# A change to a kernel

A Trainium2 kernel in raw Bass. Each change is traced through the code before it is run; then its result is given, and at the end why.

## The inputs

From the reference program:

~~~python
D_MODEL = 1024
BATCH = 1
SEQ = 256
DEPTH = 2
N_A_LAYERS = DEPTH // 2
N_B_LAYERS = DEPTH - N_A_LAYERS
CHUNK = 128
GMLP_WIDTH = 2 * D_MODEL
GMLP_GROUPS = 16
GMLP_GROUP_DIM = GMLP_WIDTH // GMLP_GROUPS
N_HEADS = 16
HEAD_DIM = D_MODEL // N_HEADS
Q_BLOCK = 128
FFN_HIDDEN = -(-8 * D_MODEL // (3 * 256)) * 256
EPS = 1e-6
CHUNK_2 = 64
HEAD_DIM_2 = 64
ROPE_THETA = 10000.0
D_FF = 2816
DSA_Q_BLOCK = 32
A_HEADS = D_MODEL // (4 * HEAD_DIM_2)
A_VDIM = 2 * HEAD_DIM_2
B_HEADS = D_MODEL // (2 * HEAD_DIM_2)
IDX_HEADS = 8
IDX_DIM = 32
TOPK_MAX = 256
C_HEADS = D_MODEL // HEAD_DIM_2
C_LEFT_CHUNKS = 8
MAX_REL = 256
REL_TABLE = MAX_REL + CHUNK_2
MIX_WIDTH = A_HEADS * A_VDIM + B_HEADS * HEAD_DIM_2
EVEN_SIZES = (2 * A_HEADS * HEAD_DIM_2, 2 * A_HEADS * HEAD_DIM_2, A_HEADS * A_VDIM,
              B_HEADS * HEAD_DIM_2, B_HEADS * HEAD_DIM_2, B_HEADS * HEAD_DIM_2,
              IDX_HEADS * IDX_DIM, IDX_DIM, IDX_HEADS)
EVEN_PROJ = sum(EVEN_SIZES)
def setup_inputs(seed=0):
    out = dict(first_inputs(seed))
    for name, value in second_inputs(seed + 1).items():
        if name != "x":
            out[name + "_2"] = value
    return out
def setup_inputs(seed=0):
    import zlib
    import numpy as np
    out = dict(_drawn_inputs(seed))
    spreads = {}
    factors = {'a_b_in': 5.176,
     'a_ln_g': 4.747,
     'a_ln_b': 52.954,
     'kv_ada_b': 2.995,
     'k_norm_g': 4.038,
     'b_q_norm_g': 3.518,
     'even_subln_2': 60.931,
     'odd_rel_bias_2': 5.204,
     'norm_g_2': 2.816}
    for name, (base, spread) in spreads.items():
        noise = np.random.default_rng([zlib.crc32(name.encode()), seed]).standard_normal(out[name].shape)
        drawn = base * np.exp(spread * noise) if base else spread * noise
        out[name] = __import__('jax').numpy.asarray(drawn.astype(out[name].dtype))
    for name, factor in factors.items():
        out[name] = (out[name] * factor).astype(out[name].dtype)
    return out
~~~

## The kernel

This version passes the check below. Parts that the changes do not touch are left out, as marked.

~~~python
from contextlib import ExitStack
import numpy as np
import concourse.bass as bass
from concourse import mybir
F32 = mybir.dt.float32
F32R = mybir.dt.float32r
ALU = mybir.AluOpType
ACT = mybir.ActivationFunctionType
AX_X = mybir.AxisListType.X
D = 1024
T = 256
F = 2816
# ... lines 13 to 17 left out
NRAW, NW = 7, 4
# ... lines 19 to 22 left out
    def add(name, src, lead, kt, groups, first=0):
        out.append((name, kt, [[(src, lead, g)] if isinstance(g, list) else g for g in groups], first))
# ... lines 25 to 27 left out
        (gs, g0), (us, u0) = gate, up
# ... lines 29 to 77 left out
def stream():
    main = []
    for name, kt, groups, first in projections():
        for gi, parts in enumerate(groups, first):
            parts = list(parts)
            for k0, k in k_pieces(kt) if width(parts) > 128 else [(0, kt)]:
                main.append(("mm", parts, k0, k, width(parts), (name, gi)))
    def piece(src, lead, c, at):
        return ("ada", [(src, lead, cols(256 * c, 256))], 0, 8, 256, at + c)
    ada = [piece("ada_w", (0,), c, 0) for c in range(24)]
    ada += [piece("kv_ada_w", (), c, 48) for c in range(8)]
# ... lines 89 to 95 stand in the diff
        for (a0, b0), (a1, b1) in zip(marks, marks[1:]):
            if a0 <= i < a1 and given < b0 + -(-(i + 1 - a0) * (b1 - b0) // (a1 - a0)):
                items.append(ada.pop(0))
                given += 1
    assert not ada
    items.append(("rows", [("x", (0,), cols(0, 1024))], 0, 2, 1024, "x"))
    items += [("rows", [("norm_g_2", (l,), cols(0, 1024))], 0, 1, 48, ("gains", l)) for l in range(2)]
    out, off = [], 0
    for kind, parts, k0, k, n, tag in items:
        out.append((kind, off, parts, k0, k, n, tag))
# ... lines 106 to 120 left out
def constants():
# ... lines 122 to 128 left out
    def rope(d):
        inv = np.float32(10000.0) ** (-np.arange(0, d, 2, dtype=np.float32) / np.float32(d))
        ang = np.arange(T, dtype=np.float32)[None, :] * inv.astype(np.float32)[:, None]
        rows = p % (d // 2)
# ... lines 133 to 149 left out
NORMS = {"a_out": dict(hv=1, early=True, halve=False), "dn0": dict(hv=2, early=True, halve=False),
# ... lines 151 to 171 left out
    def wait_ge(self, signal, key):
        v = signal.value(key, self.counting)
        if v > self.seen.get(id(signal), 0):
            self.seen[id(signal)] = v
            self.e.wait_ge(signal.sem, v)
    def then_inc(self, ins, signal, key):
        signal.n += 1
        signal.at[key] = signal.n
        ins.then_inc(signal.sem, 1)
class Ring:
    def __init__(self, bufs):
        self.bufs, self.turn, self.place, self.ends, self.before = bufs, 0, {}, {}, {}
    def begin(self, key, end):
        i = self.turn % len(self.bufs)
        self.turn += 1
        self.place[key] = i
        before = self.before[key] = self.ends.get(i)
        self.ends[i] = end
        return self.bufs[i], before
    def of(self, key):
        return self.bufs[self.place.get(key, 0)]
# ... lines 193 to 195 left out
        self.turn, self.ends = 0, {}
def build(nc, c_d, w_d, col_d, cst_d, x_d, row_d, bs_d, ws_d, rel_d, out_d):
    ctx = ExitStack()
    with ctx:
        signals = []
        def signal(name):
            signals.append(Signal(ctx.enter_context(nc.semaphore("s_" + name))))
# ... lines 203 to 205 left out
        ctx.enter_context(nc.sbuf_tensor("arena", [128, total // 4], F32))
# ... lines 207 to 259 left out
        PT = Ring([place(f"PT{i}", [128, T], F32, side + 10240 + 1024 * i) for i in range(4)])
        st = place("st", [128, 64, 4], F32, side + 14336)
        qT = place("qT", [128, 8, T], F32, big)
        kT = place("kT", [128, 8, T], F32, big + 8192)
# ... lines 264 to 267 left out
        dL = place("dL", [128, T], F32, big + 33792)
        lf = [place(f"lf{i}", [128, T], F32, big + 34816 + 1024 * i) for i in range(3)]
        dR = place("dR", [128, 4, T], F32, big + 38912)
# ... lines 271 to 292 left out
        def colat(name, i=0):
            return col[:, COL[name] + i:COL[name] + i + 1]
# ... lines 295 to 309 left out
        def inputs_of(name):
            if name in PRE:
                return der[:, DER[name], :], modcols(PRE[name][3])
            return pcols("norm_g", PLAIN[name]), None
# ... lines 314 to 328 left out
        qg = small[:, 62:63]
# ... lines 330 to 335 left out
        pairs = Ring([Pair(0), Pair(1), Pair(2)])
        fillp = Ring([Pair(0)])
        misc = Ring([bank[6], bank[7]])
        s_r, t_r, o_r = Ring([bank[2], bank[3]]), Ring([bank[4], bank[5]]), Ring([bank[6], bank[7]])
        rings = [ta, tb, Sb, Pb, PT, rl, pairs, fillp, misc, s_r, t_r, o_r]
        every, _ = stream()
        items = [it for it in every if it[0] != "rows"]
        row_off = {it[6]: it[1] for it in every if it[0] == "rows"}
        pieces = [i for i, it in enumerate(items) if it[0] == "mm"]
        order = {i: j for j, i in enumerate(pieces)}
# ... lines 346 to 355 left out
        s_sc, s_tr, s_pv = signal("scores"), signal("turned"), signal("values")
        s_hi, s_lo = signal("x_hi"), signal("x_lo")
        s_cact, s_sq, s_root, s_bias = signal("cact"), signal("squares"), signal("root"), signal("half_sums")
        s_gate, s_sideact = signal("gate"), signal("side_act")
        s_exp, s_pt = signal("exp"), signal("turned_copied")
        s_rs, s_mod, s_x, s_y = signal("rs"), signal("mod"), signal("x_new"), signal("y_scaled")
        s_prod, s_side = signal("product"), signal("side_dve")
# ... lines 363 to 369 left out
        def units(kind):
            out = []
            if kind == "even":
                for h in range(4):
                    for qb in range(2):
                        subs = [(aq[r, h, 128 * qb:128 * qb + 128], ak[r, h, 0:128 * (qb + 1)])
                                for r in (slice(0, 64), slice(64, 128))]
                        out.append(dict(u=len(out), h=h, tile=h, qb=qb, nk=128 * (qb + 1), rows=slice(0, 128), subs=subs,
# ... lines 378 to 385 stand in the diff
                                    subs=[(qq[r, h // 2, 128 * qb:128 * qb + 128], kk[r, h // 2, 0:nk])],
                                    kind={"fox": "f", "even": "b", "odd": "o"}[kind],
                                    last=h % 2 == 1 and qb == 1, first=h % 2 == 0 and qb == 0))
            return out
        class Fill:
            def __init__(self, steps):
                self.steps, self.done = steps, set()
            def step(self):
# ... lines 394 to 399 left out
            def until(self, name):
                while name not in self.done:
                    assert self.step(), name
            def finish(self):
                while self.step():
                    pass
# ... lines 406 to 442 stand in the diff
            if hv in (1, 2, 5) and c:
                return s_hi, ("h", hv, 7, m)
            return s_y, ("hf", hv, m, c)
        def bank_of(name, g, m):
            ring = fillp if g == 0 and name in ("o", "even_out", "odd_out") else pairs
            return ring.of((name, g)).rows[:, m, :]
        def tensor_program(e):
            q = Queue(e)
            def mm(out, lhsT, rhs, start, stop):
                return e.matmul(out, lhsT, rhs, start=start, stop=stop, skip_group_check=True)
# ... lines 453 to 457 left out
            def group(name, gi, src, end, ring=pairs, between=None):
                js = of_group[(name, gi)]
                pair, before = ring.begin((name, gi), end)
                hi, lo, key = src
                for j in js:
                    if between and j == js[1]:
                        between()
                    w_h, w_l, k0, kt, n = weights(j)
                    nm = n // 128
                    def product(m, k, w, xx, fresh, stop=False):
                        return mm(pair.tiles[:, m, :], w[:, k, m * 128:(m + 1) * 128], xx[:, k0 + k, :],
                                  fresh and j == js[0] and k == 0 and m % 2 == 0, stop)
                    def ready(s, k):
                        for half in range(2):
                            q.wait_ge(s, key(k0 + k, half))
                    if before and j == js[0]:
                        q.wait_ge(*before)
                    q.wait_ge(s_wh, j)
                    if j == js[-1]:
                        for m in range(nm):
                            for k in range(kt):
                                ready(s_hi, k)
                                product(m, k, w_h, hi, True)
                                ready(s_lo, k)
                                product(m, k, w_h, lo, False)
                                q.wait_ge(s_wl, j)
                                ins = product(m, k, w_l, hi, False, k == kt - 1)
                            if m == nm - 1:
                                q.then_inc(ins, s_mm, (name, gi, "end"))
                                s_mm.at["piece", j] = s_mm.n
                            yield
                    else:
                        for k in range(kt):
                            ready(s_hi, k)
                            for m in range(nm):
                                product(m, k, w_h, hi, True)
                            q.wait_ge(s_wl, j)
                            for m in range(nm):
                                product(m, k, w_l, hi, False)
                            ready(s_lo, k)
                            for m in range(nm):
                                ins = product(m, k, w_h, lo, False)
                            if k == kt - 1:
                                q.then_inc(ins, s_mm, ("piece", j))
                            yield
            def row_products(name, gi, j, k, m, src, ring):
# ... lines 504 to 514 left out
                q.wait_ge(s_lo, key(at, m))
# ... lines 516 to 523 left out
            def first_rows(name, gi, m, src):
# ... lines 525 to 536 left out
                for j in js:
                    w_h, w_l, k0, kt, n = weights(j)
                    out = pairs.of((name, gi)).rows[:, m, 0:n]
                    for k in range(kt):
                        q.wait_ge(s_lo, key(k0 + k, m))
# ... lines 542 to 548 left out
            def row_begin(name, gi, end, ring=pairs):
                pair, before = ring.begin((name, gi), end)
# ... lines 551 to 574 left out
            def rows(*args, **kw):
# ... lines 576 to 593 left out
            def stats(name):
                b, before = misc.begin(("stat", name), (s_root, name))
                q.wait_ge(s_set, "ones")
                for i in range(8):
                    q.wait_ge(s_sq, (name, i))
                    sq = ta.of(("sq", name, i // 4))[:, i % 4, :]
                    q.then_inc(mm(b[:, 0:T], ones, sq, i == 0, i == 7), s_stat, (name, i))
            def turn_h(hv, m, c, src, ready):
# ... lines 602 to 604 left out
                q.wait_ge(*ready)
# ... lines 606 to 609 left out
            def turning(name, m, c):
                def work():
                    o = NORMS[name]
                    if o["early"]:
                        turn_h(o["hv"], m, c, xs, (s_x, ("xs", name, m, c)))
                    else:
                        turn_h(o["hv"] or 14, m, c, x, (s_x, (name, m, c)))
                return work
            def tail(name, src):
                js = of_group[(name, 1)][-2:]
                n = sum(items[pieces[j]][4] for j in js)
                first, then = (2 * n, 2 * n + 1) if NORMS[name]["early"] else (n + 5, n + 6)
# ... lines 622 to 696 left out
                small_tiles(key, ring, C("bd64"), ta.of((key,)), lambda n: (2 * n, 2 * n + 1), (s_root, key))
            def rope(key, kind, nt, ring):
                q.wait_ge(s_sq, (key,))
# ... lines 700 to 718 stand in the diff
                        q.wait_ge(*before)
                    q.wait_ge(s_nrm, (kind, u["u"]))
                    p = Pb.of((kind, u["u"], 0))
                    for kb in range(u["qb"] + 1):
# ... lines 723 to 745 stand in the diff
                head_norm("q1", t_r)
                yield "second"
                yield from group("gate1", 0, h(3), (s_gate, ("gate", 1)), fillp)
                yield "own"
                steps = row_group("o", 0, h(4), (s_y, ("o", 0, 1)), fillp)
# ... lines 751 to 756 left out
            def even_fill():
                for g in range(2):
                    yield from group("bqk", g, h(7), (s_sq, (("rope", "bqk", g),)), fillp)
                    yield
# ... lines 761 to 767 stand in the diff
                    b, before = t_r.begin(("oa", n), (s_root, ("oa", n)))
                    q.wait_ge(*before)
# ... lines 770 to 775 left out
                steps = row_group("even_out", 0, h(8), (s_y, ("even_out", 0, 1)), fillp)
# ... lines 777 to 782 left out
            def odd_fill():
# ... lines 784 to 791 left out
                steps = row_group("odd_out", 0, h(12), (s_y, ("odd_out", 0, 1)), fillp)
                for _ in range(4):
                    next(steps)
                    yield
# ... lines 796 to 808 stand in the diff
            rows("a_v", 0, h(0), (s_side, ("a_v", 0)))
            rows("a_v", 1, h(0), (s_side, ("a_v", 1)))
# ... lines 811 to 843 left out
            whole("kv_k", 0, h(2), (s_side, ("qk", "kv_k0")), between=lambda: turn_again(0))
            whole("kv_k", 1, h(2), (s_side, ("qk", "kv_k1")), between=first_norm)
            row_begin("kv_v", 1, (s_sideact, ("vv", 1)))
# ... lines 847 to 853 stand in the diff
                      lambda u: [(s_side, ("qk", "q" if u["u"] < 16 else "q1")), (s_side, "dR")], True)
            end_attention("fox")
            fill.finish()
            pairs.ends[0] = fillp.ends.pop(0, pairs.ends[0])
# ... lines 858 to 861 left out
            q.then_inc(mm(b[:, 0:2], ones[0:64, :], prod, True, True), s_aux, "lam")
# ... lines 863 to 879 left out
            for qb in (1, 0):
                nk = 128 * (qb + 1)
                for jj in (0, 1):
                    used = [pairs.begin(("ix", qb, jj, n), (s_sideact, ("rl", qb, 4 * jj + 2 * n + 1))) for n in range(2)]
                    for j in range(4):
                        p, before = used[j // 2]
                        q.wait_ge(*before)
                        r = slice(32 * j, 32 * j + 32)
# ... lines 888 to 894 stand in the diff
                      if u["kind"] == "a" else
                      ((lambda kb: bv[:, kb, 64 * u["h"]:64 * u["h"] + 64]), [(s_sideact, ("v", "bv", 1))]),
                      lambda u: [(s_side, ("rope", "aqk", 1))] if u["kind"] == "a" else [(s_side, ("rope", "bqk", 1))])
            end_attention("even")
# ... lines 899 to 903 left out
            ffn(4, "dn3")
            head("dn4", "ov", 0, (s_sideact, ("v", "ov0", 1)))
# ... lines 906 to 912 stand in the diff
            attention("odd", units("odd"), fill, odd_rate, ODD_NEEDS,
                      lambda u: ((lambda kb: ov[:, kb, 64 * u["h"]:64 * u["h"] + 64]), [(s_sideact, ("v", "ov%d" % (u["u"] // 16), 1))]),
# ... lines 915 to 923 left out
        class Ahead:
# ... lines 925 to 936 left out
            def quarter(self):
# ... lines 938 to 941 left out
                    return
                self.make(i, self.part, 4)
                self.part = (self.part + 1) % 4
                self.item += self.part == 0
            def nibble(self):
                i = self.item
                if i < len(items) and (items[i][0] == "ada" or order[i] - NW < self.used):
                    self.quarter()
            def group(self, name, gi, between=None, ahead=NW, upto=None):
                for n, j in enumerate(of_group[(name, gi)][:upto]):
                    if between and n == 1:
                        between()
                    self.upto(j + (ahead if n == 0 else NW) - 1)
                    self.used = j + 1
            def tail(self, name):
                self.upto(of_group[(name, 1)][-1] + 2)
            def steps(self, name, gi, mode):
# ... lines 959 to 967 left out
        def scalar_program(e):
            q = Queue(e)
            def make(i, part, parts):
# ... lines 971 to 975 left out
                q.wait_ge(s_raw[i % NRAW], i // NRAW)
                if j >= NW:
                    q.wait_ge(s_mm, ("piece", j - NW))
                q.then_inc(e.activation(wh[j % NW][:, c], raw[i % NRAW][:, c], ACT.Copy), s_wh, (j, part))
# ... lines 980 to 1083 left out
            def gain_row(name, before):
                for c in range(2):
# ... lines 1086 to 1088 left out
                    q.then_inc(e.activation(gain[:, 512 * c:512 * c + 512], misc.of(("row", name, c))[:, :], ACT.Copy),
# ... lines 1090 to 1101 left out
            def ffn(f, name, before=None):
                t, dn = str(f), "dn" + str(f)
                scaled = not NORMS[name]["early"]
                for i in range(6):
# ... lines 1106 to 1112 left out
                    _, free = ta.begin(("gu", f, i), (s_prod, ("hid", f, i, 1)))
# ... lines 1114 to 1116 left out
                    for m in range(2):
# ... lines 1118 to 1122 left out
                        q.then_inc(e.activation(a[:, m, 0:128 * nt], pairs.of(gate).rows[:, m, 0:128 * nt], ACT.Silu, **kw),
# ... lines 1124 to 1128 left out
            def head_squares(key, ring=pairs):
                _, before = ta.begin((key,), (s_aux, (key, 1)))
# ... lines 1131 to 1146 left out
            def rope_copy(name, gi, end, ring=pairs):
                key = ("rope", name, gi)
                _, before = ta.begin((key,), end)
# ... lines 1150 to 1152 left out
            def scaled_rows(key, dst, name, gi, rc, ring=pairs):
                for n in range(2):
                    q.wait_ge(s_mm, (name, gi, n))
                    q.wait_ge(s_rs, (rc, "x", n))
                    q.then_inc(e.activation(dst[:, n, :], ring.of((name, gi)).rows[:, n, :], ACT.Copy, scale=sums(rc, n, RX)),
# ... lines 1158 to 1162 left out
            def attention(kind, us, fill, rate, needs, split):
                later = []
                def exps(u):
                    for s in range(len(u["subs"])):
# ... lines 1167 to 1171 left out
                        k, nk = st_row(kind, u, s), u["nk"]
                        q.then_inc(e.activation(pb[:, 0:nk], Sb.of(key)[:, 0:nk], ACT.Exp, scale=-1.0, bias=st[:, k, 0:1],
                                                accum_out=st[:, k, 1:2]), s_exp, key)
                def turn(u):
# ... lines 1176 to 1180 left out
                    q.then_inc(e.activation(pt[:, 0:u["nk"]], t_r.of((kind, "t", u["u"]))[:, 0:u["nk"]], ACT.Copy), s_pt, key)
                def values(u):
                    if u["last"]:
# ... lines 1184 to 1190 stand in the diff
                q.then_inc(e.activation(hh[:, tile, :], src, ACT.Copy), s_hi, ("h", hv, tile, 1))
                s_hi.at["h", hv, tile, 0] = s_hi.n
            def split_own(kind, hv, src):
                def steps(u):
# ... lines 1195 to 1206 left out
            def out_steps(name):
                steps = ahead.steps(name, 0, "N")
# ... lines 1209 to 1225 left out
            def even_fill():
                for g in range(2):
                    yield from ahead.steps("bqk", g, "T")
                    rope_copy("bqk", g, (s_side, ("rope", "bqk", g)), fillp)
# ... lines 1230 to 1236 stand in the diff
                q.wait_ge(s_side, ("even", "o", 3))
                q.then_inc(e.activation(a[:, :, :], oa[:, :, :], ACT.Square), s_sq, ("oa",))
                yield
                head_roots("oa", t_r, 1.0 / 128)
# ... lines 1241 to 1299 left out
            def values(key, name, gi, dst):
                for m in range(2):
                    q.wait_ge(s_mm, (name, gi, m))
                    q.then_inc(e.activation(dst[:, m, :], pairs.of((name, gi)).rows[:, m, :], ACT.Copy), s_sideact, (key, m))
                s_sideact.at[key] = s_sideact.n
# ... lines 1305 to 1327 left out
            fill = Fill(fox_fill())
# ... lines 1329 to 1332 left out
            q.then_inc(e.activation(el, misc.of("lam")[:, 0:2], ACT.Exp), s_sideact, "lam")
# ... lines 1334 to 1347 left out
            for qb in (1, 0):
                nk = 128 * (qb + 1)
                for j in range(8):
# ... lines 1351 to 1355 left out
                    q.then_inc(e.activation(s[:, 0:nk], p.rows[:, j % 2, 0:nk], ACT.Relu), s_sideact, ("rl", qb, j))
            ahead.group("bv", 0)
            scaled_rows("bv", bv, "bv", 0, "dn2")
            fill = Fill(even_fill())
# ... lines 1360 to 1371 left out
            fill = Fill(odd_fill())
# ... lines 1373 to 1381 left out
        def vector_program(e):
# ... lines 1383 to 1387 left out
            def make(i, part, parts):
                r = raw[i % NRAW]
                if items[i][0] == "ada":
                    c = items[i][6]
                    q.wait_ge(s_raw[i % NRAW], i // NRAW)
# ... lines 1393 to 1407 left out
                q.then_inc(tt(low[i % NRAW][:, c], r[:, c], wh[j % NW][:, c], ALU.subtract), s_wl, (j, part))
# ... lines 1409 to 1415 left out
            def first_h_of(j, acols, ready):
                q.wait_ge(s_rs, "x0")
                q.wait_ge(*ready)
# ... lines 1419 to 1449 left out
            def h_parts(hv, m, acols, shift):
                for c in range(2):
                    q.wait_ge(s_aux, ("hT", hv, m, c))
                    if c == 0 and hv != 3 and last_hf[0]:
                        q.wait_ge(*last_hf[0])
                    k = slice(4 * c, 4 * c + 4)
                    b = misc.of(("hT", hv, m, c))[:, :].rearrange("p (c t) -> p c t", c=4)
                    o = h3[:, m, k, :] if hv == 3 else hf[:, k, :]
                    key = ("hf", hv, m, c)
                    if shift is None:
                        q.then_inc(tt(o, b, along(acols[:, k]), ALU.mult), s_y, key)
                    else:
                        q.then_inc(tt(o, b, along(acols[:, k]), ALU.mult), s_side, key)
                        q.wait_ge(s_side, key)
                        q.then_inc(tt(o, o, along(shift[:, k]), ALU.add), s_y, key)
                if hv != 3:
                    lo_parts(hv, m)
            def lo_parts(hv, m):
                for c in range(2):
# ... lines 1469 to 1472 left out
                    q.then_inc(tt(hl[:, k, t], o, hh[:, k, t], ALU.subtract), s_lo, ("h", hv, 4 * c, m))
# ... lines 1474 to 1485 left out
            def modulated(name):
                src, i, scale, shift = PRE[name]
                scaled(name, pcols(src, i), scale, True)
                q.wait_ge(s_side, ("der", name))
                q.wait_ge(s_mod, ("sec", shift))
# ... lines 1491 to 1555 left out
            def rs_row(name):
                q.wait_ge(s_aux, ("rs", name))
                q.then_inc(e.tensor_copy(rsx[:, :], misc.of(("rs", name))[:, 0:T]), s_side, ("rs", name))
            def hid_lo(hv, i):
                nt = 4 if i < 5 else 2
                for m in range(2):
# ... lines 1562 to 1564 left out
                    q.then_inc(tt(hidl[:, f, t], b, hidh[:, f, t], ALU.subtract), s_lo, ("hid", hv, i, m))
# ... lines 1566 to 1599 left out
            def head_scale(key, gcol, dst, ring=pairs):
                name, gi = (key[:-1], int(key[-1])) if key[:4] == "kv_k" else (key, 0)
                q.wait_ge(s_sideact, ("hn", key))
                q.then_inc(stt(dst, ring.of((name, gi)).tiles, gcol, tb.of((key,))[:, :, :], ALU.mult, ALU.mult), s_side, ("qk", key))
            def head_begin(key):
                tb.begin((key,), (s_side, ("qk", key)))
# ... lines 1606 to 1622 left out
            def attention(kind, us, fill, rate, needs, mask, split):
                later = []
                def scores(u):
                    for s in range(len(u["subs"])):
                        key, nk = (kind, u["u"], s), u["nk"]
                        sb_, before = Sb.begin(key, (s_exp, key))
                        if before:
                            q.wait_ge(*before)
                        k = st_row(kind, u, s)
                        q.wait_ge(s_sc, key)
                        m, after = mask(u)
                        for w in after:
                            q.wait_ge(*w)
                        b = s_r.of((kind, "s", u["u"], s))
                        if m is None:
                            ins = e.tensor_scalar(sb_[:, 0:nk], b[:, 0:nk], -1.0, None, ALU.mult, ALU.min, accum_out=st[:, k, 0:1])
                        else:
                            ins = e.tensor_tensor_reduce(sb_[:, 0:nk], b[:, 0:nk], m, -1.0, 3.4e38, ALU.add, ALU.min, st[:, k, 0:1])
                        q.then_inc(ins, s_red, key)
                def normalise(u):
                    key, nk = (kind, u["u"]), u["nk"]
# ... lines 1644 to 1651 left out
                    else:
# ... lines 1653 to 1655 left out
                        q.then_inc(e.tensor_scalar(p1[:, 0:nk], p1[:, 0:nk], st[:, ks[1], 2:3], nlam, ALU.mult, ALU.mult),
                                   s_side, (*key, "p1"))
                        q.wait_ge(s_side, (*key, "p1"))
                        ins = stt(p0[:, 0:nk], p0[:, 0:nk], st[:, ks[0], 2:3], p1[:, 0:nk], ALU.mult, ALU.add)
                    q.then_inc(ins, s_nrm, key)
                def values(u):
                    if u["last"]:
# ... lines 1663 to 1669 stand in the diff
                s_lo.at["h", hv, tile, 0] = s_lo.n
            def split_fox(u):
                tile = u["tile"]
                yield
                q.wait_ge(s_pv, ("fox", u["u"]))
                q.wait_ge(s_gate, ("gate", tile // 4))
                q.then_inc(tt(gT[:, tile, :], o_r.of(("fox", "o", tile))[:, 0:T], gT[:, tile, :], ALU.mult), s_side, ("fox", "o", tile))
# ... lines 1677 to 1680 left out
            def split_even(u):
                tile = u["tile"]
                b = o_r.of(("even", "o", tile))
                yield
                if tile < 4:
                    q.wait_ge(s_pv, ("even", u["u"]))
                    q.then_inc(e.tensor_copy(oa[:, tile, :], b[:, 0:T]), s_side, ("even", "o", tile))
# ... lines 1688 to 1690 left out
            def split_odd(u):
                tile = u["tile"]
                yield
                q.wait_ge(s_pv, ("odd", u["u"]))
                q.then_inc(e.tensor_copy(oq[:, tile, :], o_r.of(("odd", "o", tile))[:, 0:T]), s_side, ("odd", "o", tile))
# ... lines 1696 to 1699 left out
            def out_steps(name):
                steps = ahead.steps(name, 0, "N")
# ... lines 1702 to 1718 left out
            def top64(qb):
                nk = 128 * (qb + 1)
# ... lines 1721 to 1729 left out
            def even_fill():
                for g, dst, scale in ((0, bq, 0.125), (1, bk, 1.0)):
                    steps = ahead.steps("bqk", g, "T")
# ... lines 1733 to 1741 left out
                for qb in range(2):
                    nk = 128 * (qb + 1)
                    o = sel[:, qb, 0:nk]
                    q.wait_ge(s_side, top[0])
                    q.then_inc(e.tensor_scalar(o, sc[:, qb, 0:nk], -3.15e38, BIG, ALU.is_lt, ALU.mult), s_side, ("gone", qb))
# ... lines 1747 to 1753 stand in the diff
                yield
                q.wait_ge(s_sideact, ("hn", "oa"))
                q.wait_ge(s_side, "sub8")
# ... lines 1757 to 1759 left out
                q.then_inc(tt(hl[:, 0:4, :], oa[:, :, :], hh[:, 0:4, :], ALU.subtract), s_lo, ("h", 8, 0, 0))
# ... lines 1761 to 1816 left out
            for g in range(4):
# ... lines 1818 to 1823 left out
                q.then_inc(tt(s[:, :, :].rearrange("p (a b) t -> p a (b t)", a=2), pairs.of(("a_v", g)).rows,
# ... lines 1825 to 1853 left out
            for g in range(4):
# ... lines 1855 to 1862 left out
                q.then_inc(tt(hidl[:, 4 * g:4 * g + 4, :], s[:, :, :], hidh[:, 4 * g:4 * g + 4, :], ALU.subtract), s_lo, ("hid", 0, g, 0))
# ... lines 1864 to 1870 left out
            boundary("dn0")
            ahead.group("kv_v", 0)
# ... lines 1873 to 1878 stand in the diff
            q.wait_ge(s_side, "lf2")
            q.then_inc(e.tensor_tensor_scan(dT[:, :], ones[:, 0:1].to_broadcast([128, T]), lf[2][:, :], 0.0, ALU.mult, ALU.add),
                       s_side, "dT")
            q.wait_ge(s_side, "dT")
            fc = C("forget")
            e.tensor_scalar(dL[:, :], dT[:, :], fc[:, 0:1], fc[:, 1:2], ALU.mult, ALU.add)
# ... lines 1885 to 1901 stand in the diff
            lo_parts(3, 1)
            ahead.group("q", 0)
            head_begin("q")
            ahead.group("gate", 0, between=lambda: head_scale("q", qg, qT[:, 0:4, :]))
            diagonal("o", pcols("post_mix_g", 1), 8)
            fill = Fill(fox_fill())
# ... lines 1908 to 1911 left out
            q.then_inc(e.tensor_scalar(sub8, colat("subln"), 1.0 - LAMBDA_INIT, None, ALU.mult), s_side, "sub8")
# ... lines 1913 to 1929 left out
            def idx_rest():
                rope("idx", 0, "32", 3, ix[:, :, :], 1.0)
                q.wait_ge(s_aux, "iw")
                for n in range(2):
                    q.then_inc(e.tensor_scalar(iw[:, n, :], misc.of("iw")[:, 128 * n:128 * n + 8], sums("dn2", n, RX), 0.0625,
# ... lines 1935 to 1938 left out
            for qb in (1, 0):
                nk = 128 * (qb + 1)
# ... lines 1941 to 1955 left out
            fill = Fill(even_fill())
# ... lines 1957 to 1975 left out
            fill = Fill(odd_fill())
# ... lines 1977 to 1986 left out
        def sync_program(e):
# ... lines 1988 to 1991 left out
            for i, (kind, off, parts, k0, kt, n, tag) in enumerate(items):
                if i >= NRAW:
                    q.wait_ge(*taken(i - NRAW))
                src = w_d[off:off + 128 * kt * n].rearrange("(p f) -> p f", p=128)
                e.dma_start(raw[i % NRAW][:, 0:kt * n], src).then_inc(s_raw[i % NRAW].sem, 16)
# ... lines 1997 to 2004 left out
        def pool_program(e):
# ... lines 2006 to 2009 left out
            q.wait_ge(s_raw[NRAW - 1], 0)
# ... lines 2011 to 2046 left out
        def _(e):
            tensor_program(e)
        @block.scalar
        def _(e):
            scalar_program(e)
        @block.vector
        def _(e):
            vector_program(e)
        @block.gpsimd
        def _(e):
            pool_program(e)
        @block.sync
        def _(e):
            sync_program(e)
def pack_stream(inputs):
    items, total = stream()
    out = np.empty((total,), np.float32)
    for kind, off, parts, k0, kt, n, tag in items:
# ... lines 2065 to 2094 left out
        "k_norm": c(np.tile(inputs["k_norm_g"], 2)), "b_f": c(np.tile(f16, 8)),
# ... lines 2096 to 2121 left out
~~~

## The check

Each version is built for the chip and then run in the instruction-level simulator with its race detector on. The run must end, and the outputs must be finite and agree with the reference within bounds. A version can fail by a data race, a semaphore race, a deadlock, NaN or inf, wrong values, a read of memory that it has not written, or a refusal by the build. The simulator fills memory that was never written with NaN and refuses most reads of bytes that still belong to an earlier tile.

## Change 1, to the kernel above

~~~diff
--- before.py
+++ after.py
@@ -89,7 +89,7 @@
     ada += [piece("ada_w", (1,), c, 24) for c in range(24)]
     items = [ada[4], ada[0], ada[5], ada[1], main[0], ada[6], ada[2], ada[7], ada[3], main[1]]
     ada, main = ada[8:], main[2:]
-    marks = [(0, 0), (4, 0), (18, 12), (26, 12), (52, 32), (60, 32), (73, 44), (82, 44), (92, 48)]
+    marks = [(0, 0), (4, 0), (18, 12), (26, 12), (46, 28), (54, 36), (70, 36), (74, 44), (82, 44), (92, 48)]
     given = 0
     for i, m in enumerate(main):
         items.append(m)
@@ -378,8 +378,8 @@
                                         kind="a", last=qb == 1, first=qb == 0))
             qq, kk, heads = {"fox": (qT, kT, 16), "even": (bq, bk, 8), "odd": (oq, ok, 16)}[kind]
             t0 = len(out) // 2
-            for h in range(heads):
-                for qb in range(2):
+            for pair in range(heads // 2):
+                for qb, h in ((qb, h) for qb in range(2) for h in (2 * pair, 2 * pair + 1)):
                     r = slice(64 * (h % 2), 64 * (h % 2) + 64)
                     nk = 128 * (qb + 1)
                     out.append(dict(u=len(out), h=h, tile=t0 + h // 2, qb=qb, nk=nk, rows=r,
@@ -406,37 +406,51 @@
         def st_row(kind, u, s):
             n = u["u"] if kind != "even" else 2 * u["u"] + s if u["u"] < 8 else 8 + u["u"]
             return n + {"fox": 0, "even": 32, "odd": 0}[kind]
+        def by_pairs(us):
+            out = []
+            for u in us:
+                if out and len(u["subs"]) == 1 and len(out[-1]) == 1 and len(out[-1][0]["subs"]) == 1:
+                    out[-1].append(u)
+                else:
+                    out.append([u])
+            return out
         def attend(us, stages, fill, rate, needs, later, nibble=lambda: None):
-            for i in range(len(us) + 5):
+            steps = by_pairs(us)
+            for i in range(len(steps) + 4):
                 for g in later[:]:
                     if next(g, "end") == "end":
                         later.remove(g)
-                for lag, name in ((4, "turn"), (5, "values"), (2, "normalise"), (1, "exps"), (0, "scores")):
-                    if 0 <= i - lag < len(us):
-                        u = us[i - lag]
+                for lag, name in ((3, "turn"), (4, "values"), (2, "normalise"), (1, "exps"), (0, "scores")):
+                    if 0 <= i - lag < len(steps):
                         for at_u, at_lag, what in needs:
-                            if u["u"] >= at_u and lag == at_lag:
+                            if steps[i - lag][0]["u"] >= at_u and lag == at_lag:
                                 fill.until(what)
                         if name in stages:
-                            stages[name](u)
+                            stages[name](steps[i - lag])
                 for _ in range(rate(i)):
                     nibble()
                     if not fill.step():
                         break
                 nibble()
+                nibble()
             for g in later[:]:
                 for _ in g:
                     pass
             later.clear()
-        FOX_NEEDS = [(16, 0, "second"), (16, 5, "own")]
+        def each(work):
+            def all_of(step):
+                for u in step:
+                    work(u)
+            return all_of
+        FOX_NEEDS = [(16, 0, "second"), (16, 4, "own")]
         EVEN_NEEDS = [(8, 0, "b")]
-        ODD_NEEDS = [(16, 0, "second"), (16, 5, "own")]
+        ODD_NEEDS = [(16, 0, "second"), (16, 4, "own")]
         def fox_rate(i):
-            return i % 5 < 4
+            return 2 if i < 5 else 1
         def even_rate(i):
             return 3 if i < 9 else 1
         def odd_rate(i):
-            return 1
+            return 2 if i < 7 else 1
         def hf_done(hv, m, c):
             if hv == 14 and c:
                 return s_sideact, ("out", m)
@@ -700,19 +714,26 @@
                 small_tiles(key, ring, C("rot" + kind), ta.of((key,)),
                             lambda n: tuple(range(2 * n, min(nt, 2 * n + 2))), (s_side, key))
             def attention(kind, us, fill, rate, needs, vt, ready, extra=False):
-                def scores(u):
-                    for what in ready(u):
+                def scores(step):
+                    for what in ready(step[0]):
                         q.wait_ge(*what)
-                    for s, (l, r) in enumerate(u["subs"]):
+                    subs = [(u, s) for u in step for s in range(len(u["subs"]))]
+                    for u, s in subs:
                         b, before = s_r.begin((kind, "s", u["u"], s), (s_red, (kind, u["u"], s)))
                         if before:
                             q.wait_ge(*before)
-                        nk, h = u["nk"], u["h"]
-                        ins = mm(b[:, 0:nk], l, r, True, not extra)
-                        if extra:
+                    for u, s in subs:
+                        l, r = u["subs"][s]
+                        ins = mm(s_r.of((kind, "s", u["u"], s))[:, 0:u["nk"]], l, r, True, not extra)
+                        if not extra:
+                            q.then_inc(ins, s_sc, (kind, u["u"], s))
+                    if extra:
+                        for u, s in subs:
+                            nk, h = u["nk"], u["h"]
                             rr = slice(32 * (h % 4), 32 * (h % 4) + 32)
-                            ins = mm(b[:, 0:nk], dL[rr, 128 * u["qb"]:128 * u["qb"] + 128], dR[rr, h // 4, 0:nk], False, True)
-                        q.then_inc(ins, s_sc, (kind, u["u"], s))
+                            ins = mm(s_r.of((kind, "s", u["u"], s))[:, 0:nk], dL[rr, 128 * u["qb"]:128 * u["qb"] + 128],
+                                     dR[rr, h // 4, 0:nk], False, True)
+                            q.then_inc(ins, s_sc, (kind, u["u"], s))
                 def turn(u):
                     b, before = t_r.begin((kind, "t", u["u"]), (s_pt, (kind, u["u"])))
                     if before:
@@ -723,23 +744,26 @@
                         c = slice(128 * kb, 128 * kb + 128)
                         ins = e.transpose(b[:, c], p[:, c], ident)
                     q.then_inc(ins, s_tr, (kind, u["u"]))
-                def values(u):
-                    if u["first"]:
-                        b, before = o_r.begin((kind, "o", u["tile"]), (s_side, (kind, "o", u["tile"])))
-                        if kind == "even" and u["tile"] >= 4:
-                            o_r.ends[o_r.place[kind, "o", u["tile"]]] = (s_lo, ("h", 8, u["tile"], 1))
+                def values(step):
+                    tile, qb = step[0]["tile"], step[0]["qb"]
+                    if step[0]["first"]:
+                        b, before = o_r.begin((kind, "o", tile), (s_side, (kind, "o", tile)))
+                        if kind == "even" and tile >= 4:
+                            o_r.ends[o_r.place[kind, "o", tile]] = (s_lo, ("h", 8, tile, 1))
                         if before:
                             q.wait_ge(*before)
-                    b = o_r.of((kind, "o", u["tile"]))
-                    q.wait_ge(s_pt, (kind, u["u"]))
-                    for what in vt(u)[1]:
-                        q.wait_ge(*what)
-                    p = PT.of((kind, u["u"]))
-                    for kb in range(u["qb"] + 1):
-                        ins = mm(b[u["rows"], 128 * u["qb"]:128 * u["qb"] + 128], vt(u)[0](kb), p[:, 128 * kb:128 * kb + 128],
-                                 kb == 0, kb == u["qb"])
-                    q.then_inc(ins, s_pv, (kind, u["u"]))
-                attend(us, dict(scores=scores, turn=turn, values=values), fill, rate, needs, [])
+                    b = o_r.of((kind, "o", tile))
+                    for u in step:
+                        q.wait_ge(s_pt, (kind, u["u"]))
+                        for what in vt(u)[1]:
+                            q.wait_ge(*what)
+                    for kb in range(qb + 1):
+                        for u in step:
+                            p = PT.of((kind, u["u"]))
+                            ins = mm(b[u["rows"], 128 * qb:128 * qb + 128], vt(u)[0](kb), p[:, 128 * kb:128 * kb + 128], kb == 0, kb == qb)
+                            if kb == qb:
+                                q.then_inc(ins, s_pv, (kind, u["u"]))
+                attend(us, dict(scores=scores, turn=each(turn), values=values), fill, rate, needs, [])
             def fox_fill():
                 yield from group("q1", 0, h(3), (s_side, ("qk", "q1")), fillp)
                 yield
@@ -761,7 +785,7 @@
                     yield
                     rope(("rope", "bqk", g), "64", 4, t_r)
                 yield "b"
-                for _ in range(13):
+                for _ in range(11):
                     yield
                 yield
                 for n in range(2):
@@ -796,13 +820,19 @@
                 for _ in range(40):
                     yield
                 yield from steps
-            def cross(into, out_of):
+            def into_attention():
+                fillp.ends[0] = pairs.ends.get(0)
+                for i in range(2):
+                    s_r.ends[i], t_r.ends[i], o_r.ends[i] = pairs.ends.get(1), pairs.ends.get(2), misc.ends.get(i)
+                pairs.ends.clear()
+                misc.ends.clear()
+            def cross(out_of):
                 for ring in out_of:
                     for before in ring.ends.values():
                         q.wait_ge(*before)
                     ring.ends.clear()
             def end_attention(name):
-                cross(None, (s_r, t_r, o_r))
+                cross((s_r, t_r, o_r))
                 pairs.turn = 1
                 pairs.ends[0] = fillp.ends.pop(0)
             stats("x0")
@@ -847,7 +877,7 @@
             tile_by_tile("kv_v", 1, of_group[("kv_v", 1)], h(2), {6: [lambda: head_norm("kv_k1")]})
             whole("q", 0, h(3), (s_side, ("qk", "q")))
             whole("gate", 0, h(3), (s_gate, ("gate", 0)), between=lambda: head_norm("q"))
-            cross(None, (pairs, misc))
+            into_attention()
             fill = Fill(fox_fill())
             attention("fox", units("fox"), fill, fox_rate, FOX_NEEDS,
                       lambda u: ((lambda kb: vv[:, kb, 64 * u["h"]:64 * u["h"] + 64]), [(s_sideact, ("vv", 1))]),
@@ -888,7 +918,7 @@
                         ins = mm(p.rows[:, j % 2, 0:nk], ix[r, jj, 128 * qb:128 * qb + 128], ix[r, 2, 0:nk], True, True)
                         q.then_inc(ins, s_aux, ("ix", qb, 4 * jj + j))
             rows("bv", 0, h(7), (s_sideact, ("v", "bv", 1)), between=lambda: rope(("rope", "aqk", 1), "64", 4, misc))
-            cross(None, (pairs, misc))
+            into_attention()
             fill = Fill(even_fill())
             attention("even", units("even"), fill, even_rate, EVEN_NEEDS,
                       lambda u: ((lambda kb: av[:, kb, 128 * u["h"]:128 * u["h"] + 128]), [(s_sideact, ("v", "av", 1))])
@@ -906,7 +936,7 @@
             rs_row("dn4")
             whole("oq", 0, h(11), (s_side, ("oq", 0)))
             whole("ok", 0, h(11), (s_side, ("ok", 0)))
-            cross(None, (pairs, misc))
+            into_attention()
             fill = Fill(odd_fill())
             for _ in range(4):
                 fill.step()
@@ -1184,7 +1214,7 @@
                         g = split(u)
                         next(g)
                         later.append(g)
-                attend(us, dict(exps=exps, turn=turn, values=values), fill, rate, needs, later, ahead.nibble)
+                attend(us, dict(exps=each(exps), turn=each(turn), values=each(values)), fill, rate, needs, later, ahead.nibble)
             def tile_hi(hv, tile, src, ready):
                 q.wait_ge(s_mm, last_mm(H_FREE[hv]))
                 q.wait_ge(*ready)
@@ -1230,7 +1260,7 @@
                     yield
                     yield
                 yield "b"
-                for _ in range(13):
+                for _ in range(11):
                     yield
                 a, before = ta.begin(("oa",), (s_aux, ("oa", 1)))
                 q.wait_ge(*before)
@@ -1663,7 +1693,7 @@
                         g = split(u)
                         next(g)
                         later.append(g)
-                attend(us, dict(scores=scores, normalise=normalise, values=values), fill, rate, needs, later, ahead.nibble)
+                attend(us, dict(scores=each(scores), normalise=each(normalise), values=each(values)), fill, rate, needs, later, ahead.nibble)
             def lo_of(hv, tile, src):
                 q.wait_ge(s_hi, ("h", hv, tile, 1))
                 q.then_inc(tt(hl[:, tile, :], src, hh[:, tile, :], ALU.subtract), s_lo, ("h", hv, tile, 1))
@@ -1747,7 +1777,7 @@
                     q.wait_ge(s_side, ("gone", qb))
                     q.then_inc(e.tensor_scalar(o, o, BIG, None, ALU.subtract), s_side, ("sel", qb))
                 yield "b"
-                for _ in range(13):
+                for _ in range(11):
                     yield
                 tb.begin(("oa",), (s_side, "oa"))
                 yield
@@ -1873,6 +1903,18 @@
             ahead.group("kv_f", 0)
             q.wait_ge(s_mm, ("kv_f", 0, "end"))
             q.then_inc(e.tensor_scalar(lf[0][:, :], pairs.of(("kv_f", 0)).tiles[:, 0, :], colat("b_f"), None, ALU.add), s_side, "lf")
+            q.then_inc(e.tensor_scalar(qg, colat("q_norm"), 0.125, None, ALU.mult), s_side, "qg")
+            q.wait_ge(s_side, "qg")
+            def k_scale(g):
+                head_scale("kv_k%d" % g, colat("k_norm"), kT[:, 4 * g:4 * g + 4, :])
+            modulated("q")
+            ahead.group("kv_k", 0, between=lambda: h_parts(3, 0, *inputs_of("q")))
+            head_begin("kv_k0")
+            def k_first():
+                k_scale(0)
+                h_parts(3, 1, *inputs_of("q"))
+            ahead.group("kv_k", 1, between=k_first)
+            head_begin("kv_k1")
             q.wait_ge(s_sideact, "lf_ln")
             q.wait_ge(s_side, "lf")
             q.then_inc(stt(lf[2][:, :], lf[0][:, :], 0.0, lf[1][:, :], ALU.min, ALU.subtract), s_side, "lf2")
@@ -1885,17 +1927,6 @@
             for j in range(4):
                 ins = e.tensor_scalar(dR[:, j, :], dT[:, :], fc[:, 2 + j:3 + j], fc[:, 6 + j:7 + j], ALU.mult, ALU.add)
             q.then_inc(ins, s_side, "dR")
-            q.then_inc(e.tensor_scalar(qg, colat("q_norm"), 0.125, None, ALU.mult), s_side, "qg")
-            q.wait_ge(s_side, "qg")
-            def k_scale(g):
-                head_scale("kv_k%d" % g, colat("k_norm"), kT[:, 4 * g:4 * g + 4, :])
-            ahead.group("kv_k", 0)
-            head_begin("kv_k0")
-            modulated("q")
-            h_parts(3, 0, *inputs_of("q"))
-            ahead.group("kv_k", 1, between=lambda: k_scale(0))
-            head_begin("kv_k1")
-            h_parts(3, 1, *inputs_of("q"))
             ahead.tail("kv_v")
             lo_parts(3, 0)
             k_scale(1)
~~~

### Trace

1. Hunks in order.
 - `marks`: where the 48 remaining ada pieces sit in the weight stream (raw slots, s_raw, s_mod).
 - `units`: fox/odd/even-b order becomes (qb, two heads) per tile.
 - `attend`: `by_pairs`, lags 3 and 4, loop of `len(steps) + 4`, one more nibble; needs and rates.
 - Tensor `scores`: both s_r banks (2, 3) claimed first, then the products, then the dL/dR products; s_sc.
 - Tensor `values`: two heads interleaved in one o_r bank; s_pv.
 - Three `range(13)` to `range(11)`.
 - `cross(None, (pairs, misc))` to `into_attention`: ring ends handed over.
 - Scalar and vector stages wrapped in `each`.
 - Vector: qg, k_scale, modulated("q") and h_parts(3, ·) moved ahead of lf2, dT, dL, dR.

2. Marks. There are 56 ada pieces, `ada = ada[8:]` leaves 48. Each main item can append one piece per interval. 26..46 gives 16 (28), 46..54 gives 8 (36), 54..70 none. 70..74 asks for 8 in four items and gets only 4: 40. Does `assert not ada` fire? In (74,44),(82,44) the condition is `given < 44`, so items 74 to 77 supply 41 to 44; then 82..92 supplies 4 in ten items. Total 48, the assert holds.

3. Is a section now too late? After 16 pieces of layer 0 and 8 of kv, piece 32 completes section 7 and 36 completes section 8. Both come no later than before (32 by about item 50, 36 by 54). Pieces 37 to 44 move later, from 73 to 77. By sizes, item 79 or so begins the second FFN, whose modulation needs them. `ahead.group` runs up to `j + NW - 1` and `tail` to last + 2, which passes item 77 while the "o" weights are made. The exact place of that modulated call is left out; if it comes after that `tail`, the shown margins fit.

4. `by_pairs`. Fox: 32 units, 16 steps: [0,1] = qb 0 heads 0,1; [2,3] = qb 1 heads 0,1; [30,31] last. Does a step straddle u = 16? No: [14,15], [16,17], so `ready(step[0])` and the needs hold for both. `first` is on unit 0 of each four, `last` on unit 3. Even: 8 "a" units have two subs and stay alone; the first b unit sees `len(out[-1][0]["subs"])` = 2 and opens its own step; 16 steps in all. Loop to i = 19 reaches step 15 at lag 4. Closed.

5. Scores and PSUM. A step has two subs, so banks 2 and 3. Heads 2p and 2p+1 use row tiles 0-63 and 64-127. Different row tiles may not write one bank at once, as the Trainium skill's PSUM page says; here they go to different banks. The accumulating dL/dR product returns to its own bank with start False, after another head's product in another bank. Head 2: main rows 0-63, extra rows 64-95, both bank 2; the version before the change, which passes, also wrote the two into one bank, and between them there is now one more matmul than before. The bits: `True` start cleared bank 2 only, so the extra adds. s_sc is incremented by head order, u then u+1, once each in both branches.

6. Values. Head even writes partitions 0-63, odd 64-127, same bank, columns 128*qb. With qb = 1 the order is even kb0 (start), odd kb0 (start), even kb1, odd kb1. Would the odd head's start clear the even head's bits while that group is open? The zero region is bank × quadrants written, 0,1 against 2,3, so no. The earlier qb 0 columns lose only bits, not data, and are complete. Both use all 128 rows, so one row tile. s_pv is incremented at kb == qb, u before u+1; split waits on the last unit, which covers both.

7. Rings with two units per step. PT has 4 buffers: at scalar step i, turn(i-3) reuses the buffers of step i-5, whose values the tensor queue issues at its step i-1. t_r has two banks: turn(i-3) needs s_pt of step i-4, done by scalar at i-1. s_r needs s_red of step i-1, issued by vector at i-1. Sb and Pb sizes are left out. "a" units already took two of each per step, with a longer turn lag; exps(i-1) needs at most turn(i-3), with four Pb buffers, which tensor issues at step i before anything that depends on it. No cycle is found.

8. Ordering of fills. Fox: group q1 is 8 yields, one more, "second" (10), gate1 8, "own" 19. The count through i is 10 + (i-4), so "own" is forced at i = 12. Row products for tiles 0-3 follow. Tile 3's values are step 7, issued at i = 11 on tensor, and the scalar/vector split resumes at the head of i = 12 and 13, before turn(10). Does tensor block on a tile whose scalar part needs a later tensor step? Scalar at 12 needs turn(9), issued by tensor at 12 before the fill. Thereafter tiles arrive every two steps, while the fill goes one step at a time; "own" keeps the same offset after tile 3 as before (21 against 20).

9. Even: two groups of 10 yields put "b" at 21. Rate 3 to i = 8 gives 27, so count = 19 + i. Scalar's `q.wait_ge(s_side, ("even", "o", 3))` is about step 33, i = 14. Tile 3 is step 7: values at i = 11, copy at 12. Two steps of slack; all three engines changed 13 to 11. Closed. Odd: 4 + 14, then 12 + i; "own" is forced at 12 at latest. Its body is partly left out, but a start early enough to stall on tile 3 would have stalled earlier under the old rate too.

10. Handover. Pair(0) to fillp, Pair(1) to s_r banks 2,3, Pair(2) to t_r banks 4,5, misc bank i to o_r bank i. These are the same banks. `before` may be None, covered by `if before` in scores, turn, values and group. The end passed is the one the pairs ring itself would wait for. After attention `cross((s_r, t_r, o_r))` waits and clears, `pairs.turn = 1`, and `fillp.ends.pop(0)` finds an entry. If a row group begins after that pop, its `before` is None; in fox the fill begins it right after "own", before that pop. Did the removed cross also cover SBUF operands? Fox waits ("qk","q") and "dR"; even waits ("rope","aqk",1), av and bv. Odd's ready list is left out.

11. Moved vector block. Tensor runs `turn_again(0)` between the pieces of kv_k 0 and first_norm in kv_k 1. Vector's first `upto(j + NW - 1)` has already supplied both kv_k pieces, so waiting for hT(3, 0) in `between` does not starve tensor. Where the second turn stands is left out, but at `kv_k` 1 vector has supplied both its pieces and two of kv_v. "lf" is still written before the block, so the kv_f pair is released. "dR" now follows, and fox scores wait for it by name. kT, at big+8192 to 16384, does not meet lf, dL or dR at 33792 and up. qg is written and waited before head_scale.

12. Weighing. No fault is found. The riskiest new access is the odd head's start in the bank with the even head's open sum; the per-quadrant zero region closes it. Remaining doubt lies in left-out lines: the odd `ready` list, first_norm, and the modulated call for the second FFN. The forecast is a pass.

Verdict before the run: it passes the check (chance of passing: 77 in 100).

### Result

The version deadlocked.

~~~text
DeadlockException: Deadlock detected!
simulate(): machine quiescent with 13 timeline(s) still parked — deadlock:
  Core 0: PE waits for DVE, DVE waits for SP, SP waits for PE.
  Core 0: PE is stuck at I-2903 (Matmult, kernel.py:745): s_normalised (Sem145) is 8 and must be >= 9. DVE I-13344 (TensorScalarPtr, kernel.py:1681) would add 1, but comes 8 instructions after I-13334, where DVE is stuck; 79 more instructions would add to it.
  Core 0: DVE is stuck at I-13334 (CustomDveAnt, kernel.py:1426): s_raw6_landed (Sem106) is 272 and must be >= 288. SP I-15646 (DMACopy, kernel.py:2027) would add 16, but SP is stuck at it; 30 more instructions would add to it.
  Core 0: SP is stuck at I-15646 (DMA
~~~

## Trying a fix

PE waits in `turn` for s_normalised 9, fox unit 8; DVE is 8 instructions short of it, waiting for s_raw6_landed 288; SP is stuck at that DMACopy. The message is cut there. 288 is the 18th fill of slot 6: item 125. With `(70, 36), (74, 44)` main 70 to 77 each carry an ada piece, so item 125 is the piece behind main 74, and its slot held item 118, main 71, order 73. That is likely a gate1 piece that PE multiplies only in later fill steps. `nibble` admits ada items unconditionally; one ada per main makes such an item wait on order r-3, whereas `order[i] - NW < self.used` presumes r-4. A repair can keep ada pieces at least two mains apart near the attention. Spreading the eight also finishes the section earlier, which a guard in `nibble` would not.

~~~diff
--- before.py
+++ after.py
@@ -90,5 +90,5 @@
     items = [ada[4], ada[0], ada[5], ada[1], main[0], ada[6], ada[2], ada[7], ada[3], main[1]]
     ada, main = ada[8:], main[2:]
-    marks = [(0, 0), (4, 0), (18, 12), (26, 12), (46, 28), (54, 36), (70, 36), (74, 44), (82, 44), (92, 48)]
+    marks = [(0, 0), (4, 0), (18, 12), (26, 12), (46, 28), (54, 36), (72, 44), (82, 44), (92, 48)]
     given = 0
     for i, m in enumerate(main):
~~~

Pieces 37 to 44 now follow mains 54, 56, 58, 60, 63, 65, 67 and 69, so none waits for a piece nearer than r-4, and none lies between main 69 and 82. The total stays 48 and the assert holds. The second FFN's section is ready before the attention. The risk is a fault that the deadlock hid: the moved fills, the later attentions, or the extra `nibble()` reaching a weight piece too early. Chance of passing: 71 in 100.

The patched version passed the check.

The run confirms that the new `marks` line removes the deadlock; the patched version was not run on a chip. It cures this fault and gives up the ada-free stretch from `main` 54 to 69. "none waits for a piece nearer than r-4" is false: the piece after `main` 54 reuses the slot of `main` 51, r-3. The gate1 piece and the section's readiness are guesses at left-out lines. The body of `taken` is left out too; that SP waits for PE is read from the message. `nibble` stays ungated, another place to mend.

## Why change 1 failed

A raw slot is reloaded only after `q.wait_ge(*taken(i - NRAW))`, so an item may be made ahead only if its slot's last tenant can be released without anything that the engine making it has still to do. The ada exemption in `nibble` ignores that. Before the change, the dense run ended at `main` 71, which likely protected it. The semaphore waits, as coded, would hang a chip too.

The trace in hindsight. Step 1 listed "one more nibble" and no step followed it. Step 2 saw 70..74 get only 4 adas and spill into 74 to 77, but step 3 tested only lateness ("the shown margins fit"), never the raw slot. Step 3's claim that item 79 or so begins the second FFN rests on no printed line. Its "from 73" is wrong: the old `marks` put piece 44 behind `main` 71. Step 7's "No cycle is found" covered attention rings only, leaving SP out.

The printed `nibble`, `NRAW, NW = 7, 4` and SP's wait sufficed to raise the doubt.

The old kernel had the same loose gate and a similar dense run. Before normalising unit 8 it made at most 18 nibble calls (steps 0 to 9), against 23 after the change (steps 0 to 5). The patched version keeps the 23 calls and the gate, and passes because the dense run is gone from that stretch.

To carry over. When a change adds run-ahead calls or moves items in a shared load ring, take each item that may be made early and check that the other engines can consume the item `NRAW` before it without waiting for anything that the making engine does later. Include item kinds that the gate exempts.
